# A change to a kernel

A Trainium2 kernel in raw Bass. Each change is traced through the code before it is run; then its result is given, and at the end why.

## The inputs

From the reference program:

~~~python
D_MODEL = 1024
BATCH = 1
SEQ = 1024
DEPTH = 1
DEC_BATCH = 1
DEC_SEQ = 256
PAST_LEN = 128
GRID_W = 64
N_HEADS_NA = 8
HEAD_DIM = 64
NA_WIDTH = N_HEADS_NA * HEAD_DIM
NA_KH = 8
NA_KW = 16
N_FOURIER_GROUPS = 4
FOURIER_GROUP_DIM = 128
FOURIER_WIDTH = N_FOURIER_GROUPS * FOURIER_GROUP_DIM
IN_WIDTH = 3 * NA_WIDTH + FOURIER_WIDTH + 2 * D_MODEL
SPLITS = (NA_WIDTH, 2 * NA_WIDTH, 3 * NA_WIDTH, 3 * NA_WIDTH + FOURIER_WIDTH,
          3 * NA_WIDTH + FOURIER_WIDTH + D_MODEL)
N_EXPERTS = 16
EXPERT_FF = 2048
EC_CAPACITY_FACTOR = 2
RMS_EPS = 1e-6
kernel_name = "hybrid_na_fnet_ec_encoder"
_drawn_inputs = setup_inputs
def setup_inputs(seed: int = 0) -> dict:
    key = jax.random.key(seed)
    ks = jax.random.split(key, 16)
    f32 = jnp.float32
    nrm = lambda k, shape, s: jax.random.normal(k, shape, f32) * s
    return {
        "x_prompt": nrm(ks[0], (BATCH, SEQ, D_MODEL), 1.0),
        "x_sample": nrm(ks[1], (DEC_BATCH, DEC_SEQ, D_MODEL), 1.0),
        "norm1_g": 1.0 + nrm(ks[2], (DEPTH, D_MODEL), 0.02),
        "w_in": nrm(ks[3], (DEPTH, D_MODEL, IN_WIDTH), D_MODEL ** -0.5),
        "q_norm_g": 1.0 + nrm(ks[4], (DEPTH, HEAD_DIM), 0.02),
        "k_norm_g": 1.0 + nrm(ks[5], (DEPTH, HEAD_DIM), 0.02),
        "rpb": nrm(ks[6], (DEPTH, N_HEADS_NA, 2 * NA_KH - 1, 2 * NA_KW - 1), 0.5),
        "w_na_out": nrm(ks[7], (DEPTH, NA_WIDTH, D_MODEL), NA_WIDTH ** -0.5),
        "w_fourier": nrm(ks[8], (DEPTH, FOURIER_WIDTH, D_MODEL), FOURIER_WIDTH ** -0.5),
        "w_out": nrm(ks[9], (DEPTH, D_MODEL, D_MODEL), D_MODEL ** -0.5),
        "norm2_g": 1.0 + nrm(ks[10], (DEPTH, D_MODEL), 0.02),
        "w_router": nrm(ks[11], (DEPTH, D_MODEL, N_EXPERTS), D_MODEL ** -0.5),
        "w_gate_e": nrm(ks[12], (DEPTH, N_EXPERTS, D_MODEL, EXPERT_FF), D_MODEL ** -0.5),
        "w_up_e": nrm(ks[13], (DEPTH, N_EXPERTS, D_MODEL, EXPERT_FF), D_MODEL ** -0.5),
        "w_down_e": nrm(ks[14], (DEPTH, N_EXPERTS, EXPERT_FF, D_MODEL), EXPERT_FF ** -0.5),
    }
def setup_inputs(seed=0):
    import zlib
    import numpy as np
    out = dict(_drawn_inputs(seed))
    spreads = {}
    factors = {'norm1_g': 4.265, 'q_norm_g': 7.334, 'k_norm_g': 8.0, 'norm2_g': 3.862}
    for name, (base, spread) in spreads.items():
        noise = np.random.default_rng([zlib.crc32(name.encode()), seed]).standard_normal(out[name].shape)
        drawn = base * np.exp(spread * noise) if base else spread * noise
        out[name] = __import__('jax').numpy.asarray(drawn.astype(out[name].dtype))
    for name, factor in factors.items():
        out[name] = (out[name] * factor).astype(out[name].dtype)
    return out
~~~

## The kernel

This version passes the check below. Parts that the changes do not touch are left out, as marked.

~~~python
from contextlib import ExitStack
import concourse.bass as bass
import concourse.mybir as mybir
import numpy as np
F32 = mybir.dt.float32
F32R = mybir.dt.float32r
BF16 = mybir.dt.bfloat16
U32 = mybir.dt.uint32
ALU = mybir.AluOpType
ACT = mybir.ActivationFunctionType
AX = mybir.AxisListType
P = 128
D = 1024
KT = D // P
S_PROMPT, S_SAMPLE = 1024, 256
TOK = S_PROMPT + S_SAMPLE
NT = TOK // P
PT_TILES = S_PROMPT // P
CHUNKS = [(0, 512), (512, 512), (1024, 256)]
BANK = 512
GRID = 64
HEADS, DH = 8, 64
# ... lines 23 to 29 left out
EXPERTS, FF = 16, 2048
FT = FF // P
CAP_P = 2 * S_PROMPT // EXPERTS
CAP_S = 2 * S_SAMPLE // EXPERTS
CAP = CAP_P + CAP_S
EPS = 1e-6
MASKED = -1e30
S_ROWS = S_SAMPLE // GRID
S_BIAS = 2 * S_ROWS - 2
RPB_H, RPB_W = 2 * KH - 1, 2 * KW - 1
ROWS = S_PROMPT // GRID
# ... lines 41 to 49 left out
A_TILES = 5
# ... lines 51 to 58 left out
RAW_SLOTS, UNIT_SLOTS, LEAD = 4, 6, 4
# ... lines 60 to 72 left out
TILES = attention_tiles()
X_PARTS = ((6, 0, 3), (7, 3, 3), (6, 6, 2))
# ... lines 75 to 79 left out
def build(nc, x, g1, w_in, q_g, k_g, rpb, w_na, w_fo, w_out, g2, w_r, w_g, w_u, w_d,
          dft_c, pos_c, pos_s, spos_c, spos_s, col_mask, y):
    ctx = ExitStack()
    with ctx:
        def sem(name):
            return ctx.enter_context(nc.semaphore(name))
        skew = nc.dram_tensor("skew_dram", (HEADS * RPB_H, GRID, SKEW), F32, kind="Internal").ap()
        shifted = nc.dram_tensor("shifted_dram", (HEADS, ROWS, PAD), F32, kind="Internal").ap()
        xn_dram = nc.dram_tensor("xn_dram", (TOK, D), F32, kind="Internal").ap()
        base = -(-nc.sbuf_base // 32) * 32
        cursor = [base]
        def region(nbytes):
            at = cursor[0]
            cursor[0] += -(-nbytes // 32) * 32
            return at
        def at(name, shape, offset, dt=F32):
            return nc.alloc_sbuf_tensor_at(name, shape, dt, offset=offset)
        def put(name, shape, dt=F32):
            return at(name, shape, region(4 * int(np.prod(shape[1:]))), dt)
        ident = put("ident", [P, P])
# ... lines 100 to 107 left out
        g2_sb = put("g2_sb", [P, KT])
        qk_g = put("qk_g", [P, 2])
        eps = put("eps", [P, 1])
        wr_sb = put("wr_sb", [P, KT, EXPERTS])
        ss = put("ss", [P, A_TILES])
        lnv = put("lnv", [P, A_TILES])
        rstd = put("rstd", [P, A_TILES])
# ... lines 115 to 118 left out
        idx_t = put("idx_t", [P, 2, EXPERTS + 1], U32)
        gate_now = put("gate_now", [P, 2])
        idx_gather = put("idx_gather", [P, 2], U32)
# ... lines 122 to 136 left out
        Z0 = cursor[0]
# ... lines 138 to 234 left out
        x1 = [at(f"x1_{u}", [P, D], lo_at[0] + 4 * D * (2 + u)) for u in range(2)]
        h2T = [at(f"h2T{u}", [P, KT, P], lo_at[0] + 4 * D * (2 + u)) for u in range(2)]
        log_tok = at("log_tok", [P, NT, EXPERTS], tail_at)
        Z[0] = route_at
        exp_tok = z("exp_tok", [P, NT, EXPERTS])
# ... lines 240 to 247 left out
        top_s = [z("top_vs", [EXPERTS, CAP_S]), z("top_is", [EXPERTS, CAP_S], U32), z("top_fs", [EXPERTS, CAP_S])]
# ... lines 249 to 252 left out
        sought = z("sought", [P, 2, EXPERTS])
        sample_at = z("sample_at", [CAP_S, EXPERTS])
        assert Z[0] <= route_at + 4 * KT * S_SAMPLE
        Z[0] = H0
        raw = [at(f"raw{s}", [P, KT * 512], H0 + 4 * KT * 512 * place) for s, place in enumerate((0, 2, 3, 1))]
        Z[0] += RAW_SLOTS * 4 * KT * 512
        xg_p = z("xg_p", [P, D])
        xg_s = z("xg_s", [P, D])
        ye_p = z("ye_p", [P, D])
        ye_s = z("ye_s", [CAP_S, D])
        assert Z[0] <= Z0
# ... lines 264 to 269 stand in the diff
        x_b = z("x_b", [P, KT, CAP], BF16)
        x_f = z("x_f", [P, KT, CAP])
        act_f = [z(f"act_f{u}", [P, 2, CAP]) for u in range(2)]
        gu = [z(f"gu{u}", [P, 2, CAP]) for u in range(2)]
        lows = [z("lows0", [P, 2, CAP])]
        lows_at = Z[0]
        lows.append(z("lows1", [P, 2, CAP]))
        y_low = [at(f"y_low{u}", [P, CAP], lows_at + 4 * CAP * u) for u in range(2)]
        yT = [at(f"yT{u}", [P, CAP], early_at + 4 * CAP * u) for u in range(2)]
        silu = [z(f"silu{u}", [P, CAP]) for u in range(2)]
        assert Z[0] <= nc.sbuf_usable_end
        ps = ctx.enter_context(nc.psum_tensor("ps", [P, 8 * BANK], F32))
        def bank(b, n=BANK, parts=slice(0, P), first=0):
            return ps[parts, b * BANK + first:b * BANK + first + n]
        def a_slot(t):
            s = t % A_SLOTS
            return ps[:, 1024 * s:1024 * s + 1024].rearrange("p (k n) -> p k n", n=P)
        def hx_hi_tile(t):
            c = t // 4
            first = P * t - CHUNKS[c][0]
            return hx_hi[c][:, :, first:first + P]
        def hx_lo_tile(t):
            c = t // 4
            first = P * t - CHUNKS[c][0]
# ... lines 294 to 298 left out
        def m_tile(t, k0, kn):
            c = t // 4
            first = P * t - CHUNKS[c][0]
# ... lines 302 to 304 left out
        def by_columns(n, c):
            if c == 2:
                return qkvT[:, n, S_PROMPT:TOK]
            half = ROWS // 2
# ... lines 309 to 382 left out
        m_gate = sem("m_gate")
# ... lines 384 to 393 left out
        o_mm = sem("o_mm")
        o_x1 = sem("o_x1")
        o_stat = sem("o_stat")
        o_xn = sem("o_xn")
        o_tr = sem("o_tr")
        o_h2 = sem("o_h2")
        o_log = sem("o_log")
        o_logc = sem("o_logc")
        x1_stored = [sem(f"x1_stored{u}") for u in range(2)]
        xn_stored = [sem(f"xn_stored{u}") for u in range(2)]
        r_tr = sem("r_tr")
        r_dve = sem("r_dve")
        r_exp = sem("r_exp")
        r_aff = sem("r_aff")
        r_shifted = sem("r_shifted")
        r_top = sem("r_top")
        raw_loaded = [sem(f"raw_loaded{s}") for s in range(RAW_SLOTS)]
# ... lines 411 to 416 stand in the diff
        gathered = sem("gathered")
        xs_cleared = sem("xs_cleared")
        scattered = sem("scattered")
        x_tr = sem("x_tr")
        x_out = sem("x_out")
        x_hi_ready = sem("x_hi_ready")
        x_b_ready = sem("x_b_ready")
        x_ready = sem("x_ready")
# ... lines 425 to 446 left out
        def raw_half(v):
            c, half = place_of(v)
# ... lines 449 to 452 left out
        def low_part(engine, e, v, signal):
            engine.wait_ge(hi_ready, e * UNITS + (v + 1))
            v %= UNITS
            engine.tensor_tensor(unit(w_lo, v), raw_half(v), unit(w_hi, v).bitcast(F32), ALU.subtract)\
                  .then_inc(signal, 1)
        block = ctx.enter_context(nc.Block())
        @block.sync
        def _(sp):
# ... lines 461 to 479 left out
            sp.dma_start(g2_sb[:, :], g2).then_inc(small_loaded, 16)
# ... lines 481 to 484 left out
            sp.dma_start(wr_sb[:, :, :], w_r.rearrange("(k p) e -> p k e", p=P)).then_inc(small_loaded, 16)
# ... lines 486 to 540 left out
            def expert_load(e, c):
                s = c % RAW_SLOTS
                n = 512 if c < 8 else 256
                w, col = ((w_g, w_u)[c % 2], c // 2 * n) if c < 8 else (w_d, (c - 8) * n)
                sp.dma_start(raw[s][:, :].rearrange("p (k n) -> p k n", n=n),
                             w[bass.ds(e, 1), :, col:col + n].rearrange("a (k p) n -> p (a k) n", p=P))\
                  .then_inc(raw_loaded[s], 16)
            def load_w_out(n):
                sp.dma_start(w_out_sb[n // 4][:, n % 4, :], w_out[P * n:P * n + P, :]).then_inc(wout_loaded[n], 16)
            sp.wait_ge(m_gate, 4 * KT)
# ... lines 551 to 559 left out
            def store_x1(t):
                sp.wait_ge(o_x1, t + 1)
                sp.dma_start(y[ts(t, P), :], x1[t % 2][:, :]).then_inc(x1_stored[t % 2], 16)
            def store_xn(t):
                sp.wait_ge(o_xn, t + 1)
                sp.dma_start(xn_dram[ts(t, P), :], xn[t % 2][:, :]).then_inc(xn_stored[t % 2], 16)
            def load_residual(t):
                sp.wait_ge(o_tr, t - 1)
                sp.wait_ge(xn_stored[t % 2], 16 * (t // 2))
                sp.dma_start(x_res[t % 2][:, :], x[ts(t, P), :]).then_inc(r_loaded[t % 2], 16)
            for t in range(PT_TILES):
                store_x1(t)
                store_xn(t)
                if t >= 1:
                    load_residual(t + 1)
            load_residual(PT_TILES + 1)
            for q in range(2 * KT, 3 * KT - 1):
                if q > 2 * KT:
                    next_gates(q)
# ... lines 579 to 604 stand in the diff
            for c in range(CHUNKS_E - RAW_SLOTS):
                wait_chunk_split(EXPERTS - 1, c)
                expert_load(EXPERTS - 1, c + RAW_SLOTS)
            for u in range(2):
                sp.wait_ge(x1_stored[u], 16 * (NT // 2))
                sp.wait_ge(xn_stored[u], 16 * (NT // 2))
            sp.wait_ge(gathered, 32 * EXPERTS)
            sp.wait_ge(scattered, 32 * EXPERTS)
        @block.gpsimd
        def _(pool):
            pool.memset(ident[:, :], 0.0).then_inc(ident_ready, 1)
            pool.memset(eps[:, :], EPS).then_inc(eps_ready, 1)
            pool.wait_ge(ident_ready, 1)
            pool.affine_select(out=ident[:, :], in_=ident[:, :], compare_op=ALU.not_equal, fill=1.0,
                               base=0, pattern=[[-1, P]], channel_multiplier=1).then_inc(ident_ready, 1)
            pool.memset(idx_t[:, :, :], 0).then_inc(const_ready, 1)
# ... lines 621 to 647 left out
            def weight_parts(hp, n):
# ... lines 649 to 652 left out
                pool.tensor_tensor(w_low[n][:, :, :], h_raw[:, :, :], w_high[n][:, :, :].bitcast(F32),
                                   ALU.subtract).then_inc(h_split, 1)
# ... lines 655 to 691 left out
            def gate_low(q, u):
                if q:
                    pool.wait_ge(m_high, 2 * q + u - 1)
                pool.tensor_tensor(w_low[u][:, :, :], m_raw[u][:, :, :], w_high[u][:, :, :].bitcast(F32),
                                   ALU.subtract).then_inc(m_split, 1)
            def branch_low(q, u):
                if q:
                    pool.wait_ge(m_w_high, 2 * q + u - 1)
                pool.tensor_tensor(m_w_lo[u][:, :, :], m_w[u][:, :, :], m_w_hi[u][:, :, :].bitcast(F32),
                                   ALU.subtract).then_inc(m_w_split, 1)
# ... lines 702 to 711 left out
            for q in range(1, 3 * KT):
                for u in range(2):
                    gate_low(q, u)
                for u in range(2):
                    branch_low(q, u)
                if q == 1:
                    pool.memset(anti[:, :], 0.0).then_inc(anti_ready, 1)
# ... lines 719 to 746 stand in the diff
                if e:
                    pool.wait_ge(scattered, 32 * e)
                pool.tensor_copy(idx_scatter[:, :], idx_t[:, :, bass.ds(e, 1)].rearrange("p a b -> p (a b)"))\
                    .then_inc(sc_count, 1)
                pool.tensor_copy(gate_now[:, :], gate_t[:, :, bass.ds(e, 1)].rearrange("p a b -> p (a b)"))\
                    .then_inc(sc_count, 1)
                pool.wait_ge(sc_count, e * 2 + 2)
                pool.sem_inc(cols_ready, 1)
                if e + 2 < EXPERTS:
                    pool.wait_ge(x_tr, 3 * (e + 2))
                    gather(e + 2)
                pool.wait_ge(y_ready, e * 4 + 5)
                apart(pool, pool_passed)
                pool.indirect_dma_start(y, bass.IndirectOffsetOnAxis(idx_scatter[:, 0:1], 0), ye_p[:, :], None,
                                        compute_op=ALU.add).then_inc(scattered, 16)
                pool.indirect_dma_start(y, bass.IndirectOffsetOnAxis(idx_scatter[0:CAP_S, 1:2], 0),
# ... lines 763 to 765 left out
        def _(act):
            act.preload_act_table_set("natural_log_exp_and_others")
            act.wait_ge(eps_ready, 1)
            def inv_rms(step, n, src, u, length):
# ... lines 770 to 773 left out
                act.activation(rstd[:, u:u + 1], lnv[:, u:u + 1], ACT.Exp, scale=-0.5).then_inc(step, 1)
# ... lines 775 to 779 left out
            def tokens_high(t):
                act.wait_ge(a_tr, t + 1)
                act.activation(hx_hi_tile(t), a_slot(t), ACT.Copy).then_inc(a_high, 1)
            def f_weight_high(g):
# ... lines 784 to 786 left out
                act.activation(f_hi[g % 2][:, :, :], f_w[g % 2][:, :, :], ACT.Copy).then_inc(f_high, 1)
# ... lines 788 to 813 left out
            with act.Fori(0, HEADS // 2) as hp:
# ... lines 815 to 831 left out
                for j in range(9):
# ... lines 833 to 837 left out
                    if j < 6:
# ... lines 839 to 842 left out
                        act.activation(sq_hi[j % 2][:, 0:cn], sq[j % 2][:, 0:cn], ACT.Copy).then_inc(h_sqh, 1)
# ... lines 844 to 850 left out
                def copied(j):
# ... lines 852 to 855 left out
                    act.activation(pT[j % 4][:, 0:blocks, :],
                                   bank(2 + j % 2, blocks * P).rearrange("p (k n) -> p k n", n=P),
                                   ACT.Copy).then_inc(p_copied, 1)
# ... lines 859 to 865 left out
            def split_high(c, u):
                if c == 1:
                    act.wait_ge(m_gate, 2 * KT)
                if c == 2:
                    act.wait_ge(o_tok, 4)
                act.activation(branch_hi[c][u][:, :, :], branch_in[c][u], ACT.Copy).then_inc(part_high, 1)
            def sigmoid(q, u):
                cn = CHUNKS[q // KT][1]
                act.wait_ge(m_gate, 2 * q + u + 1)
# ... lines 875 to 877 left out
            def gate_high(q, u):
                act.wait_ge(m_raw_loaded[u], 16 * q + 16)
                act.wait_ge(m_gate, 2 * (q - 1) + u + 1)
                act.activation(w_high[u][:, :, :], m_raw[u][:, :, :], ACT.Copy).then_inc(m_high, 1)
            def branch_high(q, u):
                act.wait_ge(m_w_loaded[u], 16 * q + 16)
                act.activation(m_w_hi[u][:, :, :], m_w[u][:, :, :], ACT.Copy).then_inc(m_w_high, 1)
# ... lines 885 to 904 left out
            def token_norm(t):
                u = t % 2
                act.wait_ge(o_x1, t + 1)
                act.activation(xn[u][:, :], x1[u][:, :], ACT.Square, accum_out=ss[:, u:u + 1]).then_inc(o_stat, 1)
# ... lines 909 to 916 left out
            act.wait_ge(r_shifted, 1)
            act.activation(exp_tok[:, 0:PT_TILES, :], log_tok[:, 0:PT_TILES, :], ACT.Exp).then_inc(r_exp, 1)
            act.preload_act_table(ACT.Sigmoid)
# ... lines 920 to 922 left out
                    if 2 * KT < q < 3 * KT - 1:
                        gate_high(q + 1, u)
                if q < 3 * KT - 1:
                    for u in range(2):
                        branch_high(q + 1, u)
# ... lines 928 to 936 stand in the diff
                act.wait_ge(raw_loaded[c % RAW_SLOTS], e * 48 + 16 * (3 * n + c // RAW_SLOTS + 1))
                if not first:
# ... lines 939 to 951 stand in the diff
                    act.wait_ge(gu_ready, e * FT + (j + 1))
                    if j >= 2:
                        act.wait_ge(gu_added, e * FT + (j - 1))
                    act.activation(lows[j % 2][:, :, :], gate_up(b)[:, :, CAP:2 * CAP], ACT.Copy)\
                       .then_inc(low_ready, 1)
                def gate(j):
# ... lines 958 to 960 left out
                    act.activation(silu[j % 2][:, :], gu[j % 2][:, 0, :], ACT.Silu).then_inc(silu_ready, 1)
                def act_high(pair):
                    act.wait_ge(act_f_ready, e * FT + (2 * pair + 2))
                    act.activation(act_b[:, 2 * pair:2 * pair + 2, :], act_f[pair % 2][:, :, :], ACT.Copy)
                    act.activation(act_hl[:, 2 * pair:2 * pair + 2, 0, :], act_f[pair % 2][:, :, :], ACT.Copy)\
# ... lines 966 to 994 left out
        def _(dve):
            dve.sem_inc(o_out, 1)
            dve.sem_inc(o_turned, 1)
            dve.sem_inc(lo_dve, LEAD)
            dve.sem_inc(y_ready, 1)
            def times_gain(out, src, gain, inner):
                return dve.tensor_tensor(out, src, gain.rearrange("p (k o) -> p k o", o=1)
                                         .broadcast_to([P, gain.shape[1], inner]), ALU.mult)
# ... lines 1003 to 1010 left out
            dve.tensor_copy(g_row[:, :], ps[:, 6 * BANK:6 * BANK + D]).then_inc(g_ready, 1)
            dve.wait_ge(g_ready, 1)
            def norm(t):
                u = t % A_TILES
                dve.wait_ge(a_stat, t * 3 + 3)
                dve.scalar_tensor_tensor(xn_a[t % A_SLOTS][:, :], x_in[u][:, :], rstd[:, u:u + 1], g_row[:, :],
                                         ALU.mult, ALU.mult).then_inc(a_norm, 1)
# ... lines 1018 to 1021 left out
            def f_weight_low(g):
                dve.wait_ge(f_high, g + 1)
                dve.tensor_tensor(f_lo[g % 2][:, :, :], f_w[g % 2][:, :, :], f_hi[g % 2][:, :, :].bitcast(F32),
                                  ALU.subtract).then_inc(f_wsplit, 1)
# ... lines 1026 to 1036 left out
            for n in range(2):
                sign = 1.0 - 2.0 * n
                dve.tensor_scalar(dft_i[:, n, 0:FD], s_part, sign, None, ALU.mult).then_inc(f_signed, 1)
                dve.tensor_scalar(dft_i[:, n, FD:2 * FD], c_part, -sign, None, ALU.mult).then_inc(f_signed, 1)
            def butterflies(g):
# ... lines 1042 to 1062 left out
                for n, scale in enumerate((SQRT_HALF, -SQRT_HALF)):
                    dve.scalar_tensor_tensor(f_part[:, 4 + n, :], f_odd[:, 0, :], scale, f_sum[:, 1, 0, :],
                                             ALU.mult, ALU.add).then_inc(f_split, 1)
                    dve.scalar_tensor_tensor(f_part[:, 6 + n, :], f_odd[:, 1, :], scale, f_sum[:, 1, 2, :],
                                             ALU.mult, ALU.add).then_inc(f_split, 1)
# ... lines 1068 to 1075 left out
            def f_outs(g):
                for half in range(2):
                    dve.wait_ge(f_pos, g * 3 + (half + 1))
                    dve.tensor_copy(ofT_p[:, g, :].rearrange("p (b a) -> p a b", a=RADIX)
                                    [:, 4 * half:4 * half + 4, :],
                                    bank(5 + half).rearrange("p (a b) -> p a b", b=P)).then_inc(f_out, 1)
# ... lines 1082 to 1092 left out
            dve.tensor_scalar(qk_g[:, 0:1], qk_g[:, 0:1], DH ** -0.5, None, ALU.mult).then_inc(const_ready, 1)
            dve.wait_ge(const_ready, CONSTS)
            with dve.Fori(0, HEADS // 2) as hp:
                def squares_low(j):
# ... lines 1097 to 1100 left out
                    dve.tensor_tensor(sq_lo[j % 2][:, 0:cn], sq[j % 2][:, 0:cn], sq_hi[j % 2][:, 0:cn].bitcast(F32),
                                      ALU.subtract).then_inc(h_sql, 1)
# ... lines 1103 to 1117 left out
                def bias_of(j):
# ... lines 1119 to 1125 left out
                    first = S_ROWS - 2 - kind
# ... lines 1127 to 1143 left out
                def normalise(t):
# ... lines 1145 to 1150 left out
                    dve.tensor_tensor(o_rows[t % 2][:, :].rearrange("p (h n) -> p h n", n=DH),
                                      bank(t % 2, P).rearrange("p (h n) -> p h n", n=DH),
                                      row_rec[:, u:u + 2].rearrange("p (h o) -> p h o", o=1)
                                      .broadcast_to([P, 2, DH]), ALU.mult).then_inc(o_scaled, 1)
                def attended(t):
# ... lines 1156 to 1163 left out
                    dve.tensor_scalar(out, src, 1.0, None, ALU.mult).then_inc(o_out, 1)
# ... lines 1165 to 1199 left out
            def token_slice(t, k0=0, kn=KT):
                u = t % 2
                dve.wait_ge(m_out, KT * (t // 4) + k0 + kn)
                if t >= 2:
                    dve.wait_ge(o_mm, t - 1)
                else:
                    dve.wait_ge(m_gate, 2 * KT)
                tokens = m_tile(t, k0, kn)
                high = m_tok_hi[u][:, k0:k0 + kn, :]
                dve.tensor_scalar(high, tokens, 1.0, None, ALU.mult).then_inc(o_high, 1)
# ... lines 1210 to 1214 left out
            def w_out_low(n):
                dve.wait_ge(wout_high, n + 1)
                dve.tensor_tensor(w_out_lo[n // 4][:, n % 4, :], w_out_sb[n // 4][:, n % 4, :],
                                  w_out_hi[n // 4][:, n % 4, :].bitcast(F32), ALU.subtract)\
                   .then_inc(wout_split, 1)
            def residual(t):
                u = t % 2
                dve.wait_ge(o_mm, t + 1)
                dve.wait_ge(r_loaded[u], 16 * (t // 2) + 16)
                if t >= 2:
                    dve.wait_ge(o_log, t - 1)
                dve.tensor_tensor(x1[u][:, :], ps[:, 1024 * u:1024 * u + 1024], x_res[u][:, :], ALU.add)\
                   .then_inc(o_x1, 1)
            def normed(t):
                u = t % 2
                dve.wait_ge(o_stat, t * 3 + 3)
                dve.tensor_scalar(xn[u][:, :], x1[u][:, :], rstd[:, u:u + 1], None, ALU.mult).then_inc(o_xn, 1)
            def gained(t):
                u = t % 2
                dve.wait_ge(o_tr, t + 1)
# ... lines 1235 to 1240 stand in the diff
                   .then_inc(o_logc, 1)
            count = [0]
            slices = [0]
            def step(instruction):
                count[0] += 1
                instruction.then_inc(r_dve, 1)
# ... lines 1247 to 1249 left out
            def shifted_logits(t0, tn, n):
                dve.wait_ge(o_logc, t0 + tn)
                step(dve.reduce_max(r_max[:, t0:t0 + tn], log_tok[:, t0:t0 + tn, :], AX.X))
                dve.tensor_tensor(log_tok[:, t0:t0 + tn, :], log_tok[:, t0:t0 + tn, :],
                                  over_experts(r_max[:, t0:t0 + tn]), ALU.subtract).then_inc(r_shifted, 1)
                dve.wait_ge(r_exp, n)
                step(dve.reduce_sum(r_sum[:, t0:t0 + tn], exp_tok[:, t0:t0 + tn, :], AX.X))
# ... lines 1257 to 1312 left out
            step(dve.tensor_copy(sought[:, :, :], columns[:, :, 0:EXPERTS]))
            for t in range(PT_TILES, NT):
# ... lines 1315 to 1317 left out
            merge(3 * KT - 1)
            for t in range(PT_TILES, NT):
                token_slice(t, KT - 1, 1)
            step(dve.tensor_tensor(from_1[:, :], sought[:, 0, :], turned[:, 0, :], ALU.is_ge))
            dve.tensor_tensor(gate_t[:, 0, 0:EXPERTS], sought[:, 0, :], turned[:, 0, :], ALU.max)
            step(dve.tensor_scalar(turned[:, 1, :], turned[:, 1, :], float(HALF), None, ALU.add))
# ... lines 1324 to 1336 stand in the diff
            dve.wait_ge(r_tr, 4)
            step(dve.tensor_copy(aff_s[:, :], bank(0, S_SAMPLE, slice(0, EXPERTS))))
            rounds(aff_s, top_s, 0, CAP_S // 8, CAP_S)
            dve.wait_ge(r_tr, 5)
            step(dve.tensor_scalar(sample_at[:, :], bank(1, EXPERTS, slice(0, CAP_S), EXPERTS),
                                   float(S_PROMPT), None, ALU.add))
            dve.tensor_copy(gate_t[0:CAP_S, 1, 0:EXPERTS], bank(1, EXPERTS, slice(0, CAP_S)))
            dve.tensor_copy(idx_t[0:CAP_S, 1, 0:EXPERTS], sample_at[:, :]).then_inc(cols_ready, 1)
            def expert_tokens(n, part):
                b, k0, kn = X_PARTS[part]
                dve.wait_ge(x_tr, 3 * n + part + 1)
                if part == 0 and n:
                    dve.wait_ge(x_b_ready, n)
                times_gain(x_f[:, k0:k0 + kn, :], bank(b, kn * CAP).rearrange("p (k n) -> p k n", n=CAP),
                           g2_sb[:, k0:k0 + kn], CAP).then_inc(x_out, 1)
            def token_low(n):
# ... lines 1353 to 1361 stand in the diff
                def add_lows(j):
                    dve.wait_ge(low_ready, e * FT + (j + 1))
                    dve.tensor_tensor(gu[j % 2][:, :, :], gate_up(2 * (j % GU_PAIRS))[:, :, 0:CAP], lows[j % 2][:, :, :],
                                      ALU.add).then_inc(gu_added, 1)
                def gated_up(j):
# ... lines 1367 to 1369 left out
                    dve.tensor_tensor(act_f[j // 2 % 2][:, j % 2, :], silu[j % 2][:, :], gu[j % 2][:, 1, :],
                                      ALU.mult).then_inc(act_f_ready, 1)
                def act_low(pair):
                    pairs = slice(2 * pair, 2 * pair + 2)
                    dve.wait_ge(act_hi_ready, e * 8 + (pair + 1))
                    dve.tensor_tensor(act_hl[:, pairs, 1, :], act_f[pair % 2][:, :, :],
                                      act_hl[:, pairs, 0, :].bitcast(F32), ALU.subtract).then_inc(act_ready, 1)
# ... lines 1377 to 1382 left out
                def gated_rows(half):
                    p, q = Y_BANKS[half]
                    cols = slice(BANK * half, BANK * half + BANK)
                    dve.wait_ge(y_tr, e * KT + (4 * half + 4))
                    dve.tensor_scalar(ye_p[:, cols], bank(p), gate_now[:, 0:1], None, ALU.mult).then_inc(y_ready, 1)
                    dve.tensor_scalar(ye_s[:, cols], bank(q, BANK, slice(0, CAP_S)), gate_now[0:CAP_S, 1:2], None,
                                      ALU.mult).then_inc(y_ready, 1)
# ... lines 1390 to 1419 left out
        def _(pe):
            def product(out, pairs):
                for n, (lhsT, rhs) in enumerate(pairs):
                    op = pe.matmul(out, lhsT, rhs, start=n == 0, stop=n == len(pairs) - 1)
                return op
# ... lines 1425 to 1487 left out
            def f_positions(g):
                mix = f_mix[g % 2]
                pe.wait_ge(f_mixed, g * 5 + 5)
                for half in range(2):
                    if g >= 1:
                        pe.wait_ge(f_out, g * 3 + (half - 2))
# ... lines 1494 to 1519 left out
            with pe.Fori(0, HEADS // 2) as hp:
# ... lines 1521 to 1547 left out
                def scores(j):
                    t, hh = j // 2, j % 2
                    first, blocks, _ = TILES[t]
                    part = slice(DH * hh, DH * hh + DH)
                    if j >= 4:
                        pe.wait_ge(s_added, hp * 20 + (j - 3))
                    pe.matmul(bank(4 + j % 4, P * blocks), qkvT[part, 0, P * t:P * t + P],
                              qkvT[part, 1, P * first:P * (first + blocks)], start=True, stop=True).then_inc(s_ready, 1)
# ... lines 1556 to 1565 left out
                def attend(j):
                    t, hh = j // 2, j % 2
                    first, blocks, _ = TILES[t]
# ... lines 1569 to 1577 left out
                def turned(t):
                    pe.wait_ge(o_scaled, hp * NT + (t + 1))
                    pe.transpose(bank(t % 2, P, first=P), o_rows[t % 2][:, :], ident[:, :]).then_inc(o_turned, 1)
# ... lines 1581 to 1602 left out
            def gate_sums(q, u):
# ... lines 1604 to 1607 left out
                three_passes(bank(gate_bank(q, u), CHUNKS[c][1]), c, u).then_inc(m_gate, 1)
            def branch_sums(q, u):
# ... lines 1610 to 1612 left out
                free = q - (2 if q < 2 * KT else 1)
                if free >= 0:
                    pe.wait_ge(m_mul, 2 * free + u + 1)
                high, low = branch_hi[c][u], branch_lo[c][u]
                product(bank(branch_bank(q, u), CHUNKS[c][1]),
# ... lines 1618 to 1629 stand in the diff
                    for n, (tokens, weights) in enumerate(passes):
                        for half in range(2):
# ... lines 1632 to 1638 stand in the diff
                if t >= 2:
                    pe.wait_ge(o_logc, t - 1)
# ... lines 1641 to 1646 stand in the diff
                pe.wait_ge(o_h2, t + 1)
                product(bank(4 + 2 * u, EXPERTS),
                        [(h2T[u][:, k, :], wr_sb[:, k, :]) for k in range(KT)]).then_inc(o_log, 1)
            for q in range(2 * KT):
                for u in range(2):
                    gate_sums(q, u)
                for u in range(2):
                    branch_sums(q, u)
            for t in range(PT_TILES):
                project(t)
                if t >= 2:
                    route(t - 2)
                if t >= 1:
                    turn(t - 1)
            q = 2 * KT
            pe.wait_ge(o_x1, PT_TILES)
# ... lines 1663 to 1667 left out
            pe.wait_ge(o_logc, PT_TILES)
            for u in range(2):
                branch_sums(q, u)
            for q in range(2 * KT + 1, 3 * KT):
                gate_sums(q, 0)
                if q == 2 * KT + 1:
                    pe.wait_ge(r_aff, 2)
                    for a in range(HALF // P):
                        op = pe.transpose(bank(6, P, slice(0, 2 * EXPERTS), P * a),
                                          aff_tok[:, 2 * a:2 * a + 2, :].rearrange("p a e -> p (a e)"), ident[:, :])
                    op.then_inc(r_tr, 1)
                if q == 3 * KT - 1:
                    pe.wait_ge(r_top, 1)
                    for n, src in enumerate((top_p[0], top_p[2])):
                        op = pe.transpose(bank(6, 2 * EXPERTS, first=2 * EXPERTS * n), src[:, :],
                                          ident[0:2 * EXPERTS, 0:2 * EXPERTS])
                    op.then_inc(r_tr, 1)
                gate_sums(q, 1)
                if q == 3 * KT - 1:
                    pe.wait_ge(r_half, 1)
                    pe.wait_ge(anti_ready, 2)
                    pe.matmul(bank(7, 2 * EXPERTS), anti[:, :], half_2[:, :, :].rearrange("p a n -> p (a n)"),
                              start=True, stop=True).then_inc(r_tr, 1)
# ... lines 1691 to 1701 stand in the diff
            op.then_inc(r_tr, 1)
            pe.wait_ge(r_top, 2)
            for n, src in enumerate((top_s[0], top_s[2])):
                op = pe.transpose(bank(1, EXPERTS, slice(0, CAP_S), EXPERTS * n), src[:, :],
                                  ident[0:EXPERTS, 0:EXPERTS])
            op.then_inc(r_tr, 1)
            def expert_transposes(n, k):
                part = k // 3
                b, k0, _ = X_PARTS[part]
                col = CAP * (k - k0)
                if k == 0:
                    pe.wait_ge(gathered, 32 * (n + 1))
                if k == X_PARTS[2][1]:
                    pe.wait_ge(x_out, 3 * n + 1)
                pe.transpose(bank(b, P, first=col), xg_s[:, P * k:P * k + P], ident[:, :])
                op = pe.transpose(bank(b, P, first=col + CAP_S), xg_p[:, P * k:P * k + P], ident[:, :])
                if k in (2, 5, 7):
                    op.then_inc(x_tr, 1)
            def split_product(out, n, v, cols, hl, b, part=None):
                part = part or range(n)
                for k in part:
                    pe.matmul(out, unit(w_hi, v)[:, k, cols], hl[:, k, :, :].rearrange("p a n -> p (a n)"),
                              start=k == 0, stop=False)
                for k in part:
                    op = pe.matmul(out[:, CAP:2 * CAP], unit(w_lo, v)[:, k, cols], b[:, k, :],
                                   start=False, stop=k == n - 1)
                return op
            def tile_of_gate_and_up(e, j):
                b = 2 * (j % GU_PAIRS)
                for n in range(2):
                    v = j // 2 * 2 + n
                    if j % 2 == 0:
                        wait_split(pe, e, v)
# ... lines 1735 to 1748 stand in the diff
                    if j == X_FIRST:
                        pe.wait_ge(y_ready, e * 4 + 1)
                    if 0 <= j - X_FIRST < KT and e + 1 < EXPERTS:
                        expert_transposes(e + 1, j - X_FIRST)
                def back(d):
                    (p, q), col = Y_BANKS[d // 4], P * (d % 4)
                    pe.wait_ge(yT_ready, e * KT + (d + 1))
                    if d == 4 and e + 1 < EXPERTS:
                        pe.wait_ge(x_out, 3 * e + 6)
                    pe.transpose(bank(p, P, first=col), yT[d % 2][:, CAP_S:CAP], ident[:, :])
                    pe.transpose(bank(q, P, slice(0, CAP_S), col), yT[d % 2][:, 0:CAP_S], ident[:, :])\
                      .then_inc(y_tr, 1)
                def down(d, k0, k1):
                    return split_product(bank(4 + d % 2, 2 * CAP), FT, 16 + d, slice(0, P), act_hl, act_b,
                                         range(k0, k1))
# ... lines 1764 to 1779 left out
                if e + 1 < EXPERTS:
                    pe.wait_ge(x_ready, e + 2)
                    pe.wait_ge(x_b_ready, e + 2)
# ... lines 1783 to 1823 left out
~~~

## The check

Each version is built for the chip and then run in the instruction-level simulator with its race detector on. The run must end, and the outputs must be finite and agree with the reference within bounds. A version can fail by a data race, a semaphore race, a deadlock, NaN or inf, wrong values, a read of memory that it has not written, or a refusal by the build. The simulator fills memory that was never written with NaN and refuses most reads of bytes that still belong to an earlier tile. The race detector takes semaphore waits and drains, with what follows from them, as order. Queue order serves between TensorE's matmuls and transposes, except in the row-tile case below; on another engine it does not order a compute instruction's write after an earlier compute instruction's read, whatever the distance. It also counts as data races, when nothing orders them, two engines on one PSUM bank and 32-partition quadrant, reads included; two matmuls from different row tiles of one tiling mode into one bank and quadrant; and two Pool instructions in which different Q7 cores both read or both write the same 16 partitions, the cores being counted from each operand's start partition. A wait on an engine's compute instruction covers its earlier compute instructions. Most reads of SBUF or PSUM bytes last written under another tensor's name are refused, padding included.

## Change 1, to the kernel above

~~~diff
--- before.py
+++ after.py
@@ -264,6 +264,8 @@
         w_hi = [z(f"w_hi{s}", [P, KT * 256], F32R) for s in range(UNIT_SLOTS)]
         w_lo = [z(f"w_lo{s}", [P, KT * 256], BF16) for s in range(UNIT_SLOTS)]
         assert Z[0] <= Z0 + 4 * (KT * TOK + KT * D)
+        xg_first = at("xg_first", [P, D], Z0 + 4 * (KT * TOK + KT * D) - 4 * 1024 * 3)
+        h2T_last = at("h2T_last", [P, KT, P], Z0 + 4 * (KT * TOK + KT * D) - 4 * 1024 * 5)
         act_hl = z("act_hl", [P, FT, 2, CAP], F32R)
         act_b = z("act_b", [P, FT, CAP], BF16)
         x_hl = z("x_hl", [P, KT, 2, CAP], F32R)
@@ -411,6 +413,9 @@
         hi_ready = sem("hi_ready")
         lo_dve = sem("lo_dve")
         first_units = sem("first_units")
+        first_low = sem("first_low")
+        first_idx = sem("first_idx")
+        first_x = sem("first_x")
         cols_ready = sem("cols_ready")
         anti_ready = sem("anti_ready")
         r_half = sem("r_half")
@@ -579,26 +584,30 @@
                 next_branches(q)
             sp.wait_ge(m_branch, 6 * KT)
             expert_load(0, 0)
-            for t in range(PT_TILES, NT):
-                store_x1(t)
-                store_xn(t)
+            store_x1(PT_TILES)
+            store_xn(PT_TILES)
+            store_x1(NT - 1)
             sp.wait_ge(o_mm, NT)
-            for c in range(1, RAW_SLOTS - 1):
-                expert_load(0, c)
+            expert_load(0, 1)
+            store_xn(NT - 1)
+            expert_load(0, 2)
             for u in range(2):
                 sp.wait_ge(x1_stored[u], 16 * (NT // 2))
                 sp.wait_ge(xn_stored[u], 16 * (NT // 2))
             sp.wait_ge(o_tr, NT)
             sp.wait_ge(o_log, NT)
+            sp.wait_ge(gathered, 32)
             expert_load(0, RAW_SLOTS - 1)
             def wait_chunk_split(e, c):
                 for v in range(UNITS):
                     if place_of(v)[0] == c:
                         wait_split(sp, e, v)
                         apart(sp, sp_passed)
-            sp.wait_ge(first_units, LEAD)
             for e in range(EXPERTS - 1):
                 for c in range(CHUNKS_E):
+                    if e == 0 and c < 2:
+                        sp.wait_ge(first_units, 2 + c)
+                        sp.wait_ge(first_low, c)
                     wait_chunk_split(e, c)
                     n = c + RAW_SLOTS
                     expert_load(e + n // CHUNKS_E, n % CHUNKS_E)
@@ -719,28 +728,41 @@
                     pool.wait_ge(anti_ready, 1)
                     pool.affine_select(out=anti[:, :], in_=anti[:, :], compare_op=ALU.not_equal, fill=1.0,
                                        base=1 - P, pattern=[[1, P]], channel_multiplier=1).then_inc(anti_ready, 1)
+            xg_count = sem("gather_cols")
+            sc_count = sem("scatter_cols")
+            pool.wait_ge(first_idx, 1)
+            pool.tensor_copy(idx_gather[:, 0:1], idx_t[:, 0, 0:1]).then_inc(xg_count, 1)
+            pool.wait_ge(m_gate, 6 * KT)
+            for u in range(2):
+                pool.wait_ge(xn_stored[u], 16 * (PT_TILES // 2))
+            pool.wait_ge(xg_count, 1)
+            pool.indirect_dma_start(xg_first[:, :], None, xn_dram[0:S_PROMPT, :],
+                                    bass.IndirectOffsetOnAxis(idx_gather[:, 0:1], 0)).then_inc(gathered, 16)
             pool.wait_ge(o_mm, NT)
             pool.memset(xg_s[:, :], 0.0).then_inc(xs_cleared, 1)
-            for v in range(LEAD):
-                low_part(pool, 0, v, first_units)
+            low_part(pool, 0, 0, first_units)
             pool.wait_ge(xs_cleared, 1)
             pool.wait_ge(cols_ready, 1)
             for u in range(2):
                 pool.wait_ge(xn_stored[u], 16 * (NT // 2))
                 pool.wait_ge(x1_stored[u], 16 * (NT // 2))
-            xg_count = sem("gather_cols")
-            sc_count = sem("scatter_cols")
+            pool.tensor_copy(idx_gather[0:CAP_S, 1:2], idx_t[0:CAP_S, 1, 0:1]).then_inc(xg_count, 1)
+            pool.wait_ge(xg_count, 2)
+            pool.indirect_dma_start(xg_s[0:CAP_S, :], None, xn_dram,
+                                    bass.IndirectOffsetOnAxis(idx_gather[0:CAP_S, 1:2], 0)).then_inc(gathered, 16)
+            pool.wait_ge(x_tr, 2)
+            for v in (2, 3):
+                low_part(pool, 0, v, first_units)
             def gather(n):
                 pool.tensor_copy(idx_gather[:, :], idx_t[:, :, bass.ds(n, 1)].rearrange("p a b -> p (a b)"))\
                     .then_inc(xg_count, 1)
-                pool.wait_ge(xg_count, n + 1)
+                pool.wait_ge(xg_count, n + 2)
                 apart(pool, pool_passed)
                 pool.indirect_dma_start(xg_p[:, :], None, xn_dram,
                                         bass.IndirectOffsetOnAxis(idx_gather[:, 0:1], 0)).then_inc(gathered, 16)
                 pool.indirect_dma_start(xg_s[0:CAP_S, :], None, xn_dram,
                                         bass.IndirectOffsetOnAxis(idx_gather[0:CAP_S, 1:2], 0))\
                     .then_inc(gathered, 16)
-            gather(0)
             pool.wait_ge(x_tr, 3)
             gather(1)
             for e in range(EXPERTS):
@@ -928,9 +950,9 @@
             act.preload_act_table_set("natural_log_exp_and_others")
             for t in range(PT_TILES, NT):
                 token_norm(t)
-            act.wait_ge(r_shifted, 2)
-            act.activation(exp_tok[:, PT_TILES:NT, :], log_tok[:, PT_TILES:NT, :], ACT.Exp).then_inc(r_exp, 1)
-            act.preload_act_table(ACT.Silu)
+            first_p, first_s = slice(CAP_S, CAP), slice(0, CAP_S)
+            act.wait_ge(x_out, 2)
+            act.activation(x_hl[:, :, 0, first_p], x_f[:, :, first_p], ACT.Copy).then_inc(first_x, 1)
             def high_part(e, v, first=False):
                 n, w = v // UNITS, v % UNITS
                 c = place_of(w)[0]
@@ -939,13 +961,22 @@
                     wait_consumed(act, e, v - UNIT_SLOTS)
                 act.activation(unit(w_hi, w), raw_half(w), ACT.Copy).then_inc(hi_ready, 1)
             act.wait_ge(o_mm, NT)
-            for v in range(LEAD):
+            high_part(0, 0, first=True)
+            act.wait_ge(r_shifted, 2)
+            act.activation(exp_tok[:, PT_TILES:NT, :], log_tok[:, PT_TILES:NT, :], ACT.Exp).then_inc(r_exp, 1)
+            act.preload_act_table(ACT.Silu)
+            high_part(0, 1, first=True)
+            act.activation(x_b[:, :, first_p], x_f[:, :, first_p], ACT.Copy).then_inc(first_x, 1)
+            for v in (2, 3):
                 high_part(0, v, first=True)
             def token_high(n):
                 act.wait_ge(x_out, 3 * n + 3)
                 act.activation(x_hl[:, :, 0, :], x_f[:, :, :], ACT.Copy).then_inc(x_hi_ready, 1)
                 act.activation(x_b[:, :, :], x_f[:, :, :], ACT.Copy).then_inc(x_b_ready, 1)
-            token_high(0)
+            act.wait_ge(x_out, 3)
+            act.activation(x_hl[:, :, 0, first_s], x_f[:, :, first_s], ACT.Copy).then_inc(x_hi_ready, 1)
+            act.wait_ge(first_x, 2)
+            act.activation(x_b[:, :, first_s], x_f[:, :, first_s], ACT.Copy).then_inc(x_b_ready, 1)
             for e in range(EXPERTS):
                 def low_sums(j):
                     b = 2 * (j % GU_PAIRS)
@@ -1235,6 +1266,12 @@
                 dve.wait_ge(x1_stored[u], 16 * (t // 2) + 16)
                 times_gain(h2T[u][:, :, :], ps[:, 2048 + 1024 * u:2048 + 1024 * u + 1024]
                            .rearrange("p (k n) -> p k n", n=P), g2_sb[:, :], P).then_inc(o_h2, 1)
+            def scaled_logits(t):
+                u = t % 2
+                dve.wait_ge(o_log, t + 1)
+                dve.wait_ge(o_stat, t * 3 + 3)
+                dve.tensor_scalar(log_tok[:, t, :], bank(4 + 2 * u, EXPERTS), rstd[:, u:u + 1], None, ALU.mult)\
+                   .then_inc(o_logc, 1)
             def logits(t):
                 dve.wait_ge(o_log, t + 1)
                 dve.tensor_scalar(log_tok[:, t, :], bank(4 + 2 * (t % 2), EXPERTS), 1.0, None, ALU.mult)\
@@ -1324,13 +1361,23 @@
             step(dve.tensor_tensor(sought[:, 1, :], sought[:, 1, :], turned[:, 1, :], ALU.subtract))
             step(dve.tensor_tensor(sought[:, 1, :], sought[:, 1, :], from_1[:, :], ALU.mult))
             step(dve.tensor_tensor(sought[:, 1, :], sought[:, 1, :], turned[:, 1, :], ALU.add))
-            dve.tensor_copy(idx_t[:, 0, 0:EXPERTS], sought[:, 1, :])
-            for t in range(PT_TILES, NT):
-                residual(t)
-                normed(t)
-            for t in range(PT_TILES, NT):
-                gained(t)
-                logits(t)
+            dve.tensor_copy(idx_t[:, 0, 0:EXPERTS], sought[:, 1, :]).then_inc(first_idx, 1)
+            residual(PT_TILES)
+            normed(PT_TILES)
+            dve.wait_ge(o_xn, PT_TILES + 1)
+            gained(PT_TILES)
+            residual(NT - 1)
+            dve.wait_ge(o_mm, NT)
+            for half in range(2):
+                k0 = KT // 2 * half
+                dve.wait_ge(x_tr, half + 1)
+                times_gain(x_f[:, k0:k0 + KT // 2, CAP_S:CAP], bank(half).rearrange("p (k n) -> p k n", n=P),
+                           g2_sb[:, k0:k0 + KT // 2], P).then_inc(x_out, 1)
+            scaled_logits(PT_TILES)
+            dve.wait_ge(o_tr, NT)
+            times_gain(h2T_last[:, :, :], ps[:, 3072:4096].rearrange("p (k n) -> p k n", n=P), g2_sb[:, :], P)                .then_inc(o_h2, 1)
+            normed(NT - 1)
+            scaled_logits(NT - 1)
             shifted_logits(PT_TILES, NT - PT_TILES, 2)
             dve.tensor_tensor(aff_tok_s[:, :, :], exp_tok[:, PT_TILES:NT, :], over_experts(r_sum[:, PT_TILES:NT]),
                               ALU.mult).then_inc(r_aff, 1)
@@ -1353,9 +1400,17 @@
                 dve.wait_ge(x_hi_ready, n + 1)
                 dve.tensor_tensor(x_hl[:, :, 1, :], x_f[:, :, :], x_hl[:, :, 0, :].bitcast(F32), ALU.subtract)\
                    .then_inc(x_ready, 1)
-            for part in range(3):
-                expert_tokens(0, part)
-            token_low(0)
+            dve.wait_ge(first_x, 1)
+            dve.tensor_tensor(x_hl[:, :, 1, CAP_S:CAP], x_f[:, :, CAP_S:CAP], x_hl[:, :, 0, CAP_S:CAP].bitcast(F32),
+                              ALU.subtract).then_inc(first_x, 1)
+            low_part(dve, 0, 1, first_low)
+            dve.wait_ge(x_tr, 3)
+            times_gain(x_f[:, :, 0:CAP_S], bank(7, KT * CAP_S).rearrange("p (k n) -> p k n", n=CAP_S), g2_sb[:, :], CAP_S)\
+                .then_inc(x_out, 1)
+            dve.wait_ge(x_hi_ready, 1)
+            dve.wait_ge(first_x, 3)
+            dve.tensor_tensor(x_hl[:, :, 1, 0:CAP_S], x_f[:, :, 0:CAP_S], x_hl[:, :, 0, 0:CAP_S].bitcast(F32),
+                              ALU.subtract).then_inc(x_ready, 1)
             for e in range(EXPERTS):
                 def split(v):
                     low_part(dve, e, v, lo_dve)
@@ -1618,12 +1673,12 @@
                         [(m_w_hi[u][:, k, :], high[:, k, :]) for k in range(4)]
                         + [(m_w_hi[u][:, k, :], low[:, k, :]) for k in range(4)]
                         + [(m_w_lo[u][:, k, :], high[:, k, :]) for k in range(4)]).then_inc(m_branch, 1)
-            def project(t):
+            def project(t, k0=0, k1=KT):
                 u = t % 2
                 pe.wait_ge(o_tok, t + 1)
                 if t >= 2:
                     pe.wait_ge(o_x1, t - 1)
-                for k in range(KT):
+                for k in range(k0, k1):
                     if t == 0:
                         pe.wait_ge(wout_split, k + 1)
                     passes = ((m_tok_hi, w_out_hi), (m_tok_hi, w_out_lo), (m_tok_lo, w_out_hi))
@@ -1632,7 +1687,8 @@
                             op = pe.matmul(bank(2 * u + half), tokens[u][:, k, :],
                                            weights[k // 4][:, k % 4, BANK * half:BANK * half + BANK],
                                            start=k == 0 and n == 0, stop=k == KT - 1 and n == 2)
-                op.then_inc(o_mm, 1)
+                if k1 == KT:
+                    op.then_inc(o_mm, 1)
             def turn(t):
                 u = t % 2
                 pe.wait_ge(o_xn, t + 1)
@@ -1641,6 +1697,14 @@
                 for k in range(KT):
                     op = pe.transpose(ps[:, 2048 + 1024 * u + P * k:2048 + 1024 * u + P * k + P],
                                       xn[u][:, P * k:P * k + P], ident[:, :])
+                op.then_inc(o_tr, 1)
+            def turn_unscaled(t):
+                u = t % 2
+                pe.wait_ge(o_x1, t + 1)
+                pe.wait_ge(o_logc, t - 1)
+                for k in range(KT):
+                    op = pe.transpose(ps[:, 2048 + 1024 * u + P * k:2048 + 1024 * u + P * k + P],
+                                      x1[u][:, P * k:P * k + P], ident[:, :])
                 op.then_inc(o_tr, 1)
             def route(t):
                 u = t % 2
@@ -1691,11 +1755,23 @@
                 for u in range(2):
                     branch_sums(q, u)
             pe.wait_ge(m_sig, 6 * KT)
-            for t in range(PT_TILES, NT):
-                project(t)
-            for t in range(PT_TILES, NT):
-                turn(t)
-                route(t)
+            def route_last():
+                pe.wait_ge(o_h2, NT)
+                product(bank(6, EXPERTS),
+                        [(h2T_last[:, k, :], wr_sb[:, k, :]) for k in range(KT)]).then_inc(o_log, 1)
+            project(PT_TILES)
+            project(NT - 1, 0, KT // 2)
+            turn_unscaled(PT_TILES)
+            pe.wait_ge(gathered, 16)
+            for half in range(2):
+                for k in range(KT // 2 * half, KT // 2 * (half + 1)):
+                    op = pe.transpose(ps[:, P * k:P * k + P], xg_first[:, P * k:P * k + P], ident[:, :])
+                op.then_inc(x_tr, 1)
+            project(NT - 1, KT // 2, KT)
+            route(PT_TILES)
+            turn_unscaled(NT - 1)
+            route_last()
+            pe.wait_ge(x_out, 2)
             pe.wait_ge(r_aff, 3)
             for a in range(NT - PT_TILES):
                 op = pe.transpose(bank(0, P, slice(0, EXPERTS), P * a), aff_tok_s[:, a, :], ident[:, :])
@@ -1735,14 +1811,19 @@
                     op = split_product(bank(b + n, 2 * CAP), KT, v, slice(P * (j % 2), P * (j % 2) + P), x_hl, x_b)
                 op.then_inc(gu_ready, 1)
             pe.sem_inc(down_ready, KT)
+            pe.wait_ge(gathered, 32)
             for k in range(KT):
-                expert_transposes(0, k)
-            pe.wait_ge(first_units, LEAD)
+                op = pe.transpose(bank(7, P, first=CAP_S * k), xg_s[:, P * k:P * k + P], ident[:, :])
+            op.then_inc(x_tr, 1)
             pe.wait_ge(x_ready, 1)
             pe.wait_ge(x_b_ready, 1)
+            pe.wait_ge(first_units, 1)
+            pe.wait_ge(first_low, 1)
             tile_of_gate_and_up(0, 0)
             for e in range(EXPERTS):
                 for j in range(1, FT):
+                    if e == 0 and j == 2:
+                        pe.wait_ge(first_units, 3)
                     if j >= GU_PAIRS:
                         pe.wait_ge(gu_added, e * FT + (j - GU_PAIRS + 1))
                     tile_of_gate_and_up(e, j)
~~~

### Trace

1. Hunks in order.
 - `xg_first` and `h2T_last` are placed at Z0+61440 and Z0+53248.
 - Semaphores `first_low`, `first_idx`, `first_x` are new.
 - SP: the stores of tiles 8 and 9 are interleaved with raw loads 1 and 2. Load 3 also waits `gathered` 32. The chunk reload waits are split.
 - Pool: an early gather of prompt rows, low parts 0, 2, 3, a separate sample gather, and `xg_count` shifted by one.
 - ACT: expert 0's token split is cut into `first_p` and `first_s`, with `first_x` counting.
 - DVE: `scaled_logits`, a new order for the tail of tiles 8 and 9, `x_f` filled in two halves plus a sample part, and low part 1.
 - PE: split `project`, `turn_unscaled`, transposes of `xg_first` to banks 0-1, `route_last`, sample transposes to bank 7, and new unit waits.

2. Placement. A w_hi slot is 8*256*4 = 8192 B and six take 49152. A w_lo slot is 4096 B and six take 24576. The sum is 73728, the asserted limit. So `h2T_last` (53248..57344) is w_lo slot 1 and `xg_first` (61440..65536) is slot 3. The gather waits `m_gate` 48 and `xn_stored` 64. The earlier tenant of slot 3 is declared in omitted lines, so nothing is concluded about it. `h2T_last` is written after `o_tr` 10, later than `o_mm` 10.

3. Are those slots overwritten too early? w_lo[1] is written by `low_part(dve, 0, 1, first_low)`, after `scaled_logits(NT - 1)` waited `o_log` 10, which follows `route_last`. w_lo[3] is written by Pool after `pool.wait_ge(x_tr, 2)`, which follows both transposes of `xg_first`. Pool's part 0 touches slot 0 only. Closed.

4. SP and stores. Can Pool's wait for `xn_stored` 64 be met by tile 8's store? `load_residual(8)` and `load_residual(9)` each wait 64 on their parity before the data that leads to stores 8 and 9. The 64 is therefore complete first. The gather source is `xn_dram[0:S_PROMPT, :]`, so it does not meet the stores of rows 1024 and up.

5. `gathered`. The first DMA gives 16. The second follows `pool.wait_ge(o_mm, NT)`, and PE issues the last part of `project(9)` only after `wait_ge(gathered, 16)`. Partial increments therefore cannot mix, the hazard that the Trainium skill's DMA page describes for a shared semaphore. `gather(1)` follows `x_tr` 3, which follows PE's wait for 32. `xg_count` runs 1, 2, 3, and `n + 2` for n=1 is 3. Closed.

6. PE banks. `project(8)` uses banks 0-1 and the first half of `project(9)` uses 2-3. `turn_unscaled(8)` waits `o_x1` 9, so the DVE read of banks 0-1 is over, and it writes 4-5. The `xg_first` transposes write bank 0 (k 0..3) and bank 1 (k 4..7). The has_written bits of banks 2-3 stay untouched, so `project(9, 4, 8)` continues its sum; its `start` is true only at k=0. DVE reads bank 0 after `x_tr` 1, and its own wait for `o_mm` 10 comes later than both transposes anyway.

7. Tile 8 arithmetic. h2T now holds x1 times g2. The logits have tokens on partitions, and `scaled_logits` multiplies by rstd per token, which equals the old order of scaling. rstd columns 0 and 1 are distinct and `o_stat` 27 and 30 are waited. x1[0] under h2T[0]: `gained(8)` waits `o_tr` 9 and `x1_stored[0]` 80, and `o_xn` 9 covers DVE's own read. For tile 9, h2T[1] is not used, so x1[1] survives for `normed(9)`.

8. Banks 6-7. `turn_unscaled(9)` follows `o_x1` 10, and DVE's earlier reads of those banks precede it. `route_last` writes bank 6 after `o_h2` 10. Sample transposes go to bank 7 at columns 32k; the last ends at 224+128 = 352. Each later one overwrites the padding of the previous. DVE reads 256 columns after `x_tr` 3. Closed.

9. Deadlock? DVE residual(9) needs `o_mm` 10, which needs the first gather, which needs `first_idx` (before residual(8)) and stores of tiles 0..7. ACT finishes `token_norm(9)` before waiting `x_out` 2. DVE gives that before `normed(9)`. SP's `store_xn(9)` waits `o_xn` 10, which needs nothing later from SP. `cols_ready` leads to the sample gather, then to `x_tr` 3, then to `x_out` 3. No cycle is found.

10. Unit waits. Units 0 and 2 are chunk 0, and 1 and 3 are chunk 1. `first_units` reaches 1, 2, 3 for units 0, 2, 3, and `first_low` reaches 1 for unit 1. SP waits (2, 0) and then (3, 1). PE waits (1, 1) for j=0,1 and 3 at j=2. All match. The totals x_tr=3, x_out=3, x_hi_ready=x_b_ready=x_ready=1 match what expert 1 expects.

11. `first_x`. Increments: A1 is ACT's `x_hl[:, :, 0, first_p]`. D is DVE's `x_hl[:, :, 1, CAP_S:CAP]` after `wait_ge(first_x, 1)`. A2 is ACT's `x_b[:, :, first_p]`. Are D and A2 ordered? A2 follows `r_shifted` 2, the Exp and `high_part(0, 1)`. D follows DVE's `r_exp` 2, the sample rounds and `r_tr` 5. Exp's increment precedes A2, and D does not wait for hi_ready; `low_part(dve, 0, 1, ...)` waits hi_ready 2 only after D and still before A2 need be done. ACT waits for D nowhere before A2. So the two are unordered.

12. Is there a wait between those values? `act.wait_ge(first_x, 2)` stands before the `first_s` write of x_b. The value 2 can be made by A1+D or by A1+A2. DVE's later `wait_ge(first_x, 3)` is the full total and is sound.

13. A counterargument: ACT has already waited `x_out` 3, and DVE issues that after D, so A1+D already give 2 when the wait is reached. The wait never blocks, and the data do not depend on it: `first_p` and `first_s` are disjoint bytes, and `x_b_ready` on the later ACT instruction covers the earlier one. The count is still shared by two engines, with D and A2 unordered and a threshold between them. That is the pattern of a wait that different increments can meet.

14. Other data: `x_f` is written earlier than before, now after `o_mm` 10 but before the sample routing ends. Whether its bytes meet the routing buffers depends on omitted addresses, so nothing is claimed.

15. Weighing. The data paths, banks and counts close where the lines are printed. The one irregular item is the mixed `first_x` wait for 2. It would show as a semaphore race, with no wrong value. Step 13 leaves a real possibility that the check accepts it, since the needed count is already ordered before the wait. The forecast is a semaphore race at `act.wait_ge(first_x, 2)`, with moderate confidence.

Verdict before the run: it fails with a semaphore race (chance of passing: 46 in 100).

### Result

The version passed the check. It also gave the right result on a Trainium2 chip.

## Why change 1 passed

A near version failed with a data race:

~~~text
RaceCondition: Single-core race (core 0)
WRITE(h2T0_190) without proper synchronization with prior op READ(x1_0_188) which is DVE instruction #667, but this WRITE is only synchronized with DVE instructions through #666.
Prior Instruction I-7811 : DVE TensorScalarPtr wait:S[o_stat]>=27 out=[dt.float32@xn0_186_set:[[1024, 128], [1, 1024]]] in=[dt.float32@x1_0_188_set:[[1024, 128], [1, 1024]], dt.float32@rstd_62_set:[[5, 128], [1, 1]]] op0=AluOpType.mult reverse0=False op1=AluOpType.bypass reverse1=False apply_transpose=False is_tensor_scalar_addr=False is_scalar_tensor_tensor=False is_tensor_tensor_scan=False negate_second_output=False  update:S[o_xn]++1
[cut]
~~~

From that version to this one:

~~~diff
--- before.py
+++ after.py
@@ -266,4 +266,5 @@
         assert Z[0] <= Z0 + 4 * (KT * TOK + KT * D)
         xg_first = at("xg_first", [P, D], Z0 + 4 * (KT * TOK + KT * D) - 4 * 1024 * 3)
+        h2T_last = at("h2T_last", [P, KT, P], Z0 + 4 * (KT * TOK + KT * D) - 4 * 1024 * 5)
         act_hl = z("act_hl", [P, FT, 2, CAP], F32R)
         act_b = z("act_b", [P, FT, CAP], BF16)
@@ -736,5 +737,5 @@
                 pool.wait_ge(xn_stored[u], 16 * (PT_TILES // 2))
             pool.wait_ge(xg_count, 1)
-            pool.indirect_dma_start(xg_first[:, :], None, xn_dram,
+            pool.indirect_dma_start(xg_first[:, :], None, xn_dram[0:S_PROMPT, :],
                                     bass.IndirectOffsetOnAxis(idx_gather[:, 0:1], 0)).then_inc(gathered, 16)
             pool.wait_ge(o_mm, NT)
@@ -1364,4 +1365,5 @@
             residual(PT_TILES)
             normed(PT_TILES)
+            dve.wait_ge(o_xn, PT_TILES + 1)
             gained(PT_TILES)
             residual(NT - 1)
@@ -1373,5 +1375,6 @@
                            g2_sb[:, k0:k0 + KT // 2], P).then_inc(x_out, 1)
             scaled_logits(PT_TILES)
-            gained(NT - 1)
+            dve.wait_ge(o_tr, NT)
+            times_gain(h2T_last[:, :, :], ps[:, 3072:4096].rearrange("p (k n) -> p k n", n=P), g2_sb[:, :], P)                .then_inc(o_h2, 1)
             normed(NT - 1)
             scaled_logits(NT - 1)
@@ -1753,4 +1756,8 @@
                     branch_sums(q, u)
             pe.wait_ge(m_sig, 6 * KT)
+            def route_last():
+                pe.wait_ge(o_h2, NT)
+                product(bank(6, EXPERTS),
+                        [(h2T_last[:, k, :], wr_sb[:, k, :]) for k in range(KT)]).then_inc(o_log, 1)
             project(PT_TILES)
             project(NT - 1, 0, KT // 2)
@@ -1764,5 +1771,5 @@
             route(PT_TILES)
             turn_unscaled(NT - 1)
-            route(NT - 1)
+            route_last()
             pe.wait_ge(x_out, 2)
             pe.wait_ge(r_aff, 3)
~~~

The riskiest place is `gained(PT_TILES)`. It writes `h2T[0]`, which is placed on the same bytes as `x1[0]`, and `normed(PT_TILES)` has just read `x1[0]` on the same engine. In the earlier order `turn` waited `pe.wait_ge(o_xn, t + 1)`, so the DVE wait for `o_tr` also proved that `normed` had finished. `turn_unscaled` waits only for `o_x1` and `o_logc`, so for tile 8 `o_tr` 9 proves nothing about that read. `dve.wait_ge(o_xn, PT_TILES + 1)` restores the proof: value 9 is the increment of the tile 8 `normed`.

The near version lacks that line. Its message names exactly this pair: the prior read of `x1_0_188` is the TensorScalarPtr that waits `o_stat` >= 27 and increments `o_xn`, DVE instruction #667. The write to `h2T0_190` is synchronized only through #666. The deciding rule is in the check: queue order on DVE does not order a write after an earlier read.

The forecast fault does not exist. ACT reaches `act.wait_ge(first_x, 2)` after `act.wait_ge(x_out, 3)`. DVE issues that third `x_out` increment after its own `first_x` increment, and a wait on an engine's compute instruction covers its earlier compute instructions.

The trace in hindsight. Step 12 went wrong: "The value 2 can be made by A1+D or by A1+A2." It treated the threshold as open at the wait. Step 13 then found the closing fact, that `act.wait_ge(x_out, 3)` stands first and DVE issues that increment after D. A1 and D have therefore landed on every schedule, and A2, still possibly in flight, can only raise the count above 2. Step 13 then dropped that fact in its last sentence, and step 15 assumed without checking that two engines counting on one semaphore with a threshold between their increments are a race in themselves. The check as printed does not say so. Here the needed increments are already proven before the wait, and the version passed.

Step 7 did close the real risk, with "`o_xn` 9 covers DVE's own read", but it did not compare `turn` with `turn_unscaled`. That comparison shows that the new line replaces an order the PE used to carry. Step 15 therefore ranked the harmless `first_x` wait above it. The other recounted numbers (61440, 53248, 64, 80, 27, 30, 352) hold.

To carry over. When a stage is changed to start from an earlier semaphore, list what its old wait proved for others, above all for a later write on the same engine over aliased bytes. Before calling a shared counter racy, check whether an earlier wait already guarantees the increments that the threshold needs.
